# A change to a kernel

A Trainium2 kernel in Tile. Each change is traced through the code before it is run; then its result is given, and at the end why.

## The inputs

From the reference program:

~~~python
D_MODEL = 1024
BATCH = 1
SEQ = 512
DEPTH = 1
CHUNK = 64
D_PLE = 256
D_FF = 2816
D_CONV = 512
CONV_WIDTH = 31
N_HEADS_GLA = 4
D_GLA_K = 256
D_GLA_V = 512
HEAD_K = D_GLA_K // N_HEADS_GLA
HEAD_V = D_GLA_V // N_HEADS_GLA
GATE_RANK = 16
GATE_TAU = 16.0
D_MIX = D_CONV + D_GLA_V
D_IN = 2 * D_CONV + 2 * D_GLA_K + 2 * D_GLA_V + GATE_RANK
EPS = 1e-6
SPLIT_POINTS = (
    D_CONV,
    2 * D_CONV,
    2 * D_CONV + D_GLA_K,
    2 * D_CONV + 2 * D_GLA_K,
    2 * D_CONV + 2 * D_GLA_K + D_GLA_V,
    2 * D_CONV + 2 * D_GLA_K + 2 * D_GLA_V,
)
kernel_name = "hymba_conformer_gla_macaron_block"
_drawn_inputs = setup_inputs
def setup_inputs(seed: int = 0) -> dict:
    key = jax.random.key(seed)
    ks = jax.random.split(key, 24)
    f32 = jnp.float32
    def w(k, shape, fan_in):
        return jax.random.normal(k, shape, f32) * (fan_in ** -0.5)
    def gain(k, shape):
        return 1.0 + 0.05 * jax.random.normal(k, shape, f32)
    def bias(k, shape, scale=0.02):
        return scale * jax.random.normal(k, shape, f32)
    return {
        "x": jax.random.normal(ks[0], (BATCH, SEQ, D_MODEL), f32),
        "p": jax.random.normal(ks[1], (DEPTH, BATCH, SEQ, D_PLE), f32),
        "ffn1_norm": gain(ks[2], (DEPTH, D_MODEL)),
        "ffn1_w_in": w(ks[3], (DEPTH, D_MODEL, 2 * D_FF), D_MODEL),
        "ffn1_w_out": w(ks[4], (DEPTH, D_FF, D_MODEL), D_FF),
        "mix_norm": gain(ks[5], (DEPTH, D_MODEL)),
        "w_in": w(ks[6], (DEPTH, D_MODEL, D_IN), D_MODEL),
        "conv_w": w(ks[7], (DEPTH, CONV_WIDTH, D_CONV), CONV_WIDTH),
        "conv_b": bias(ks[8], (DEPTH, D_CONV)),
        "conv_ln_g": gain(ks[9], (DEPTH, D_CONV)),
        "conv_ln_b": bias(ks[10], (DEPTH, D_CONV)),
        "gate_w_up": w(ks[11], (DEPTH, GATE_RANK, D_GLA_K), GATE_RANK),
        "gate_b": bias(ks[12], (DEPTH, D_GLA_K), 0.1),
        "gla_norm": gain(ks[13], (DEPTH, D_GLA_V)),
        "w_out": w(ks[14], (DEPTH, D_MIX, D_MODEL), D_MIX),
        "ffn2_norm": gain(ks[15], (DEPTH, D_MODEL)),
        "ffn2_w_in": w(ks[16], (DEPTH, D_MODEL, 2 * D_FF), D_MODEL),
        "ffn2_w_out": w(ks[17], (DEPTH, D_FF, D_MODEL), D_FF),
        "ple_norm": gain(ks[18], (DEPTH, D_MODEL)),
        "ple_w_gate": w(ks[19], (DEPTH, D_MODEL, D_MODEL), D_MODEL),
        "ple_w_proj": w(ks[20], (DEPTH, D_PLE, D_MODEL), D_PLE),
        "final_norm": gain(ks[21], (D_MODEL,)),
    }
def setup_inputs(seed=0):
    import zlib
    import numpy as np
    out = dict(_drawn_inputs(seed))
    spreads = {}
    factors = {'conv_b': 4.328,
     'conv_ln_g': 2.813,
     'conv_ln_b': 7.918,
     'gate_b': 4.252,
     'gla_norm': 3.4,
     'ffn2_norm': 3.552,
     'ple_norm': 7.471}
    for name, (base, spread) in spreads.items():
        noise = np.random.default_rng([zlib.crc32(name.encode()), seed]).standard_normal(out[name].shape)
        drawn = base * np.exp(spread * noise) if base else spread * noise
        out[name] = __import__('jax').numpy.asarray(drawn.astype(out[name].dtype))
    for name, factor in factors.items():
        out[name] = (out[name] * factor).astype(out[name].dtype)
    return out
~~~

## The kernel

This version passes the check below.

~~~python
from contextlib import ExitStack
import concourse.bass as bass
import concourse.tile as tile
from concourse import mybir
from concourse.masks import make_identity
from concourse._compat import with_exitstack
F32 = mybir.dt.float32
F32R = mybir.dt.float32r
I32 = mybir.dt.int32
AF = mybir.ActivationFunctionType
ALU = mybir.AluOpType
PSUM = bass.MemoryType.PSUM
P = 128
SEQ = 512
D = 1024
DC = D // P
DFF = 2816
D_CONV = 512
WIDTH = 31
PAD = WIDTH - 1
HK = 64
HV = 128
CH = 64
NCH = SEQ // CH
TB = SEQ // P
RANK = 16
D_PLE = 256
EPS = 1e-6
FFN1_CUTS = ((0, 8), (8, 16), (16, 22))
FFN2_CUTS = ((0, 12), (12, 22))
class Ordered:
    def __init__(self, tc, engine):
        self.tc, self.engine, self.on, self.last = tc, engine, False, None
    def __getattr__(self, name):
        call = getattr(self.engine, name)
        def run(*args, **kwargs):
            inst = call(*args, **kwargs)
            if self.on:
                if self.last is not None:
                    self.behind(inst, self.last)
                self.last = inst
            return inst
        return run
    def behind(self, inst, first):
        self.tc.add_manual_dep(inst.ins, first.ins.name,
                               mybir.DependencyInfo(mybir.DependencyClass.NoSync, mybir.DependencyReason.DATA),
                               reason="order")
@with_exitstack
def block_kernel(ctx: ExitStack, tc: tile.TileContext, a: dict, out: bass.AP):
    nc = tc.nc
    pe, dve, act = (Ordered(tc, e) for e in (nc.tensor, nc.vector, nc.scalar))
    pool = nc.gpsimd
    def in_order(on):
        for e in (pe, dve, act):
            e.on, e.last = on, None
    cp = ctx.enter_context(tc.tile_pool(name="const", bufs=1))
    big = ctx.enter_context(tc.tile_pool(name="big", bufs=1))
    wp = ctx.enter_context(tc.tile_pool(name="w", bufs=1))
    tp = ctx.enter_context(tc.tile_pool(name="tmp", bufs=2))
    pp = ctx.enter_context(tc.tile_pool(name="ps", bufs=8, space=PSUM))
    uid = [0]
    def nm(s):
        uid[0] += 1
        return f"{s}_{uid[0]}"
    NA = 41
    NCV = 4
    def bt(dt=F32, s="a"):
        return big.tile([P, SEQ], dt, tag="A", bufs=NA, name=nm(s))
    def cvt(dt=F32, s="cv"):
        return big.tile([P, SEQ], dt, tag="CV", bufs=NCV, name=nm(s))
    def tmp(s, w=SEQ, dt=F32, bufs=2):
        return tp.tile([P, w], dt, tag=s, bufs=bufs, name=nm(s))
    def bank():
        return pp.tile([P, SEQ], F32, tag="mm", bufs=7, name=nm("ps"))
    def aux():
        return pp.tile([P, SEQ], F32, tag="aux", bufs=1, name=nm("ax"))
    ident = cp.tile([P, P], F32, name="ident")
    make_identity(nc, ident)
    ones = cp.tile([P, 1], F32, name="ones")
    pool.memset(ones, 1.0)
    negh = cp.tile([P, 16], F32, name="negh")
    pool.memset(negh, -0.5)
    vecs = [("ffn1_norm", 8), ("mix_norm", 8), ("ffn2_norm", 8), ("ple_norm", 8),
            ("conv_b", 4), ("conv_ln_g", 4), ("conv_ln_b", 4), ("gate_b", 2), ("gla_norm", 4)]
    nrow = sum(n for _, n in vecs) - 8
    vcols = {}
    def columns(names, n, tile_name, queue):
        row = cp.tile([n, P], F32, name=tile_name + "r")
        col = cp.tile([P, n], F32, name=tile_name)
        r0 = 0
        for name, m in names:
            queue.dma_start(out=row[r0:r0 + m, :], in_=a[name][0].rearrange("(r p) -> r p", p=P))
            for c in range(m):
                vcols[name, c] = col[:, r0 + c:r0 + c + 1]
            r0 += m
        ps = bank()
        pe.transpose(ps[:, 0:n], row, ident[:n, :n])
        return dve.tensor_copy(col, ps[:, 0:n])
    def vec(name, c):
        return vcols[name, c]
    warm = cp.tile([P, 1], F32, name="warm")
    act.copy(warm, ones)
    in_order(True)
    columns(vecs[:1], 8, "vcol1", nc.sync)
    xt = [[None, None] for _ in range(TB)]
    def load_x(e):
        for t in range(TB):
            xt[t][e] = bt(s="x")
            nc.sync.dma_start(out=xt[t][e], in_=a["x"][0, t * P:(t + 1) * P, e * SEQ:(e + 1) * SEQ])
    def split(src, s, alloc=bt):
        hi, lo = alloc(F32R, s + "H"), alloc(F32R, s + "L")
        h_, l_ = hi, lo
        if len(src.shape) == 3:
            h_, l_ = (t.rearrange("p (k c) -> p k c", k=src.shape[1]) for t in (hi, lo))
        act.copy(h_, src)
        dve.tensor_tensor(out=l_, in0=src, in1=h_.bitcast(F32), op=ALU.subtract)
        return hi, lo
    def gsplit(src, g, s):
        hi = bt(F32R, s + "H")
        act.activation(hi, src, AF.Copy, scale=g)
        lo = bt(F32R, s + "L")
        dve.scalar_tensor_tensor(out=lo, in0=src, scalar=g, in1=hi.bitcast(F32),
                                 op0=ALU.mult, op1=ALU.subtract)
        return hi, lo
    def load(src, k0, nk, c0, ncol):
        raw = wp.tile([P, 2048], F32, tag="raw", bufs=2, name=nm("wr"))
        r3 = raw[:, :nk * ncol].rearrange("p (k c) -> p k c", k=nk)
        nc.sync.dma_start(out=r3, in_=src[k0 * P:(k0 + nk) * P, c0:c0 + ncol]
                          .rearrange("(k p) c -> p k c", p=P))
        return r3
    def parts(r3):
        nk, nc_ = r3.shape[1], r3.shape[2]
        hi = wp.tile([P, 1024], F32R, tag="wh", bufs=6, name=nm("wh"))
        lo = wp.tile([P, 1024], F32R, tag="wl", bufs=6, name=nm("wl"))
        h3 = hi[:, :nk * nc_].rearrange("p (k c) -> p k c", k=nk)
        l3 = lo[:, :nk * nc_].rearrange("p (k c) -> p k c", k=nk)
        act.copy(h3, r3)
        dve.tensor_tensor(out=l3, in0=r3, in1=h3.bitcast(F32), op=ALU.subtract)
        return h3, l3
    def weights(src, k0, nk, c0, ncol, cut):
        r3 = load(src, k0, nk, c0, ncol)
        return [parts(r3[:, :, c:c + cut]) for c in range(0, ncol, cut)]
    def weights_k(src, k0, nk, c0):
        r3 = load(src, k0, nk, c0, SEQ)
        return [parts(r3[:, k:k + 2, :]) for k in range(0, nk, 2)]
    def mm3(ps, wh, wl, xh, xl, first, last):
        pe.matmul(ps, wh, xh, start=first, stop=False)
        pe.matmul(ps, wh, xl, start=False, stop=False)
        pe.matmul(ps, wl, xh, start=False, stop=last)
    def ahead(src, c0, ncol):
        r3 = load(src, 0, DC, c0, ncol)
        blocks = []
        for c in range(0, ncol, P):
            w = []
            for k in range(0, DC, 4):
                hi, lo = (bt(F32R, "wa").rearrange("p (k c) -> p k c", k=4) for _ in range(2))
                act.copy(hi, r3[:, k:k + 4, c:c + P])
                dve.tensor_tensor(out=lo, in0=r3[:, k:k + 4, c:c + P], in1=hi.bitcast(F32), op=ALU.subtract)
                w.append((hi, lo))
            blocks.append(w)
        return blocks
    def rows_of(w, k):
        (wh, wl), kk = (w[k // 4], k % 4) if isinstance(w, list) else (w, k)
        return wh[:, kk, :], wl[:, kk, :]
    def zblock(w, x, mid=None):
        ps = bank()
        for k in range(DC):
            if k == 4 and mid is not None:
                mid()
            wh, wl = rows_of(w, k)
            mm3(ps, wh, wl, *x[k], k == 0, k == DC - 1)
        return ps
    def rsqrt_mean(ss, n, w, bufs=3, between=None):
        ms = tmp("ms", 16)[:, :w]
        dve.tensor_scalar(ms, ss, 1.0 / n, EPS, ALU.mult, ALU.add)
        r = tmp("rs0", 16)[:, :w]
        pool.tensor_tensor(out=r, in0=ms, in1=negh[:, :w], op=ALU.pow)
        if between is not None:
            between()
        t = tmp("rs1", 16)[:, :w]
        dve.tensor_tensor(out=t, in0=r, in1=r, op=ALU.mult)
        dve.tensor_tensor(out=t, in0=t, in1=ms, op=ALU.mult)
        dve.tensor_scalar(t, t, -0.5, 1.5, ALU.mult, ALU.add)
        rs = tmp(f"rs{bufs}", 16, bufs=bufs)[:, :w]
        dve.tensor_tensor(out=rs, in0=r, in1=t, op=ALU.mult)
        return rs
    def spread(col, copy=True):
        ps = aux()
        for j in range(TB):
            pe.matmul(ps[:, j * P:(j + 1) * P], col[:, j:j + 1].to_broadcast([P, P]), ident,
                      start=True, stop=True)
        if not copy:
            return ps
        bc = tmp("bc", bufs=3)
        act.copy(bc, ps)
        return bc
    def colsum(srcs):
        ps = aux()
        n = 0
        for s in srcs:
            for j in range(TB):
                pe.matmul(ps[:, n * TB + j:n * TB + j + 1], s[:, j * P:(j + 1) * P], ones,
                          start=True, stop=True)
            n += 1
        if n == 1:
            return ps[:, 0:TB]
        t = tmp("cs", 16)[:, :TB]
        dve.tensor_reduce(out=t, in_=ps[:, :n * TB].rearrange("p (n j) -> p j n", j=TB),
                          axis=mybir.AxisListType.X, op=ALU.add)
        return t
    class Norm:
        def __init__(self):
            self.acc = tmp("sqacc", bufs=1)
            self.n = 0
        def add(self, h):
            if self.n == 0:
                act.activation(self.acc, h, AF.Square)
            else:
                sq = tmp("sq")
                act.activation(sq, h, AF.Square)
                dve.tensor_tensor(out=self.acc, in0=self.acc, in1=sq, op=ALU.add)
            self.n += 1
        def rows(self):
            return rsqrt_mean(colsum([self.acc]), D, TB)
        def finish(self):
            return spread(self.rows())
    ffn1_in = a["ffn1_w_in"][0]
    hT = [big.tile([P, SEQ], F32, tag="H", bufs=DC, name=nm("h")) for _ in range(DC)]
    hg, xps = [], []
    def turn_x(c):
        ps = bank()
        for t in range(TB):
            pe.transpose(ps[:, t * P:(t + 1) * P], xt[t][c // 4][:, (c % 4) * P:(c % 4 + 1) * P], ident)
        xps.append(ps)
    def split_x(c):
        hg.append(gsplit(xps[c], vec("ffn1_norm", c), "hg"))
    def take(ps, w, ks, x, which=(0, 1, 2)):
        for k in ks:
            xh, xl = x[k]
            for i in which:
                pe.matmul(ps, w[i == 2][:, k, :], xl if i == 1 else xh,
                          start=(k == 0 and i == 0), stop=(k == DC - 1 and i == 2))
    ssx = tmp("ssx", 16)
    def square_x(e, ts):
        for t in ts:
            junk = tmp("sq")
            act.activation(junk, xt[t][e], AF.Square, accum_out=ssx[:, 2 * t + e:2 * t + e + 1])
    load_x(0)
    raw_g0 = load(ffn1_in, 0, DC, 0, P)
    load_x(1)
    raw_u0 = load(ffn1_in, 0, DC, DFF, P)
    for c in range(4):
        turn_x(c)
    pg0, pu0 = bank(), bank()
    square_x(0, (0, 1, 2))
    split_x(0)
    split_x(1)
    wg0 = parts(raw_g0)
    raw_g1 = load(ffn1_in, 0, DC, P, P)
    take(pg0, wg0, (0, 1), hg, (0, 1))
    take(pg0, wg0, (0, 1), hg, (2,))
    split_x(2)
    take(pg0, wg0, (2,), hg)
    split_x(3)
    take(pg0, wg0, (3,), hg)
    act.copy(hT[0], xps[0])
    square_x(0, (3,))
    square_x(1, (0, 1))
    dve.tensor_copy(hT[1], xps[1])
    turn_x(4)
    split_x(4)
    turn_x(5)
    take(pg0, wg0, (4,), hg)
    split_x(5)
    act.copy(hT[2], xps[2])
    dve.tensor_copy(hT[3], xps[3])
    wu0 = parts(raw_u0)
    raw_u1 = load(ffn1_in, 0, DC, DFF + P, P)
    turn_x(6)
    take(pg0, wg0, (5,), hg)
    split_x(6)
    turn_x(7)
    take(pu0, wu0, (0, 1), hg)
    take(pg0, wg0, (6,), hg)
    split_x(7)
    take(pu0, wu0, (2, 3), hg)
    take(pg0, wg0, (7,), hg)
    square_x(1, (2, 3))
    take(pu0, wu0, range(4, DC), hg)
    early = (parts(raw_g1), parts(raw_u1))
    for c in range(4, DC, 2):
        act.copy(hT[c], xps[c])
        dve.tensor_copy(hT[c + 1], xps[c + 1])
    def constants():
        columns(vecs[1:], nrow, "vcol", act)
        cwrow = bt(s="cwrow")[0:WIDTH, :]
        act.dma_start(out=cwrow, in_=a["conv_w"][0])
        cw = cp.tile([P, 4 * WIDTH], F32, name="cw")
        ps = bank()
        for c in range(4):
            pe.transpose(ps[:, c * WIDTH:(c + 1) * WIDTH], cwrow[:, c * P:(c + 1) * P], ident[:WIDTH, :WIDTH])
        dve.tensor_copy(cw, ps[:, 0:4 * WIDTH])
        gwu = cp.tile([2 * RANK, 2 * P], F32, name="gwu")
        for i in range(2):
            act.dma_start(out=gwu[i * RANK:(i + 1) * RANK, :], in_=a["gate_w_up"][0])
        mean = cp.tile([P, P], F32, name="mean")
        pool.memset(mean, 1.0 / D_CONV)
        zero = cp.tile([P, HV], F32, name="zero")
        pool.memset(zero, 0.0)
        m1 = cp.tile([P, 4, CH], F32, name="m1")
        m2 = cp.tile([P, 4, CH], F32, name="m2")
        mask = cp.tile([P, 4, CH], I32, name="mask")
        pool.memset(m1, 1.0)
        pool.memset(m2, 1.0)
        pool.affine_select(out=m1, in_=m1, compare_op=ALU.is_gt, fill=0.0, base=0,
                           pattern=[[0, 4], [-1, CH]], channel_multiplier=1)
        pool.affine_select(out=m2, in_=m2, compare_op=ALU.is_gt, fill=0.0, base=-CH,
                           pattern=[[0, 4], [-1, CH]], channel_multiplier=1)
        pool.tensor_copy(mask[0:CH], m1[0:CH])
        pool.tensor_copy(mask[CH:P], m2[CH:P])
        nbias = cp.tile([P, 2], F32, name="nbias")
        for j in range(2):
            dve.tensor_scalar(nbias[:, j:j + 1], vec("gate_b", j), -1.0, None, ALU.mult)
        return cw, gwu, mean, zero, mask, nbias
    made = []
    def first_rows():
        pe.on = False
        s2 = ssx[:, 0:2 * TB].rearrange("p (t e) -> p t e", e=2)
        dve.tensor_tensor(out=ssx[:, 8:8 + TB], in0=s2[:, :, 0], in1=s2[:, :, 1], op=ALU.add)
        made.append(constants())
        in_order(False)
        return spread(rsqrt_mean(ssx[:, 8:8 + TB], D, TB))
    def ffn(w_in, w_out, hg, rows, gname, cuts, early=None, meanwhile={}):
        rsb = None
        norm = Norm()
        nhg = []
        for f0, f1 in cuts:
            acts = []
            for f in range(f0, f1, 2):
                if early is None:
                    wg = weights(w_in, 0, DC, f * P, 2 * P, P)
                    wu = weights(w_in, 0, DC, DFF + f * P, 2 * P, P)
                else:
                    wg, wu = [None, early[0]], [None, early[1]]
                out = [None, None]
                if early is not None:
                    out[0] = pg0, pu0
                    early = None
                for i in range(2):
                    if out[i] is None:
                        out[i] = zblock(wg[i], hg), zblock(wu[i], hg)
                    if rsb is None:
                        out[1] = zblock(wg[1], hg), zblock(wu[1], hg)
                        rsb = rows()
                    pg, pu = out[i]
                    g1 = tmp("g1")
                    dve.tensor_tensor(out=g1, in0=pg, in1=rsb, op=ALU.mult)
                    s = tmp("s")
                    act.activation(s, g1, AF.Silu)
                    u1 = tmp("u1")
                    dve.tensor_tensor(out=u1, in0=pu, in1=rsb, op=ALU.mult)
                    m = tmp("m")
                    dve.tensor_tensor(out=m, in0=u1, in1=s, op=ALU.mult)
                    acts.append(split(m, "act", cvt if f - f0 < 2 else bt))
            nk = (f1 - f0) // 2
            for n in range(0, DC, 2):
                wa = [weights(w_out, f0 + i * nk, nk, n * P, 2 * P, P) for i in range(2)]
                if f1 == cuts[-1][1] and n in meanwhile:
                    meanwhile[n]()
                for i in range(2):
                    ps = bank()
                    for k in range(2 * nk):
                        wh, wl = wa[k // nk][i]
                        mm3(ps, wh[:, k % nk, :], wl[:, k % nk, :], *acts[k],
                            k == 0, k == 2 * nk - 1)
                    h = hT[n + i]
                    dve.scalar_tensor_tensor(out=h, in0=ps, scalar=0.5, in1=h,
                                             op0=ALU.mult, op1=ALU.add)
                    if f1 == cuts[-1][1]:
                        nhg.append(gsplit(h, vec(gname, n + i), "hg"))
                        norm.add(h)
        return nhg, norm
    w_in = a["w_in"][0]
    w_ahead = []
    meanwhile = {2: lambda: w_ahead.append(ahead(w_in, D_CONV, 2 * P)),
                 4: lambda: w_ahead.append(ahead(w_in, 0, 2 * P))}
    hg, norm = ffn(ffn1_in, a["ffn1_w_out"][0], hg, first_rows, "mix_norm", FFN1_CUTS, early, meanwhile)
    cw, gwu, mean, zero, mask, nbias = made[0]
    C_Q, C_K = 2 * D_CONV, 2 * D_CONV + 256
    C_V, C_R, C_G = C_K + 256, C_K + 768, C_K + 1280
    in_order(True)
    def pair(c0):
        r3 = load(w_in, 0, DC, c0, 2 * P)
        return [r3[:, :, i * P:(i + 1) * P] for i in range(2)]
    glu, acc, conv = [], [cvt() for _ in range(4)], []
    def conv_steps(c):
        y, g, tap = acc[c], glu[c], cw[:, c * WIDTH:(c + 1) * WIDTH]
        dve.tensor_scalar(y, g, tap[:, PAD:WIDTH], vec("conv_b", c), ALU.mult, ALU.add)
        yield
        for w in range(PAD):
            late = PAD - w
            dve.scalar_tensor_tensor(out=y[:, late:], in0=g[:, 0:SEQ - late], scalar=tap[:, w:w + 1],
                                     in1=y[:, late:], op0=ALU.mult, op1=ALU.add)
            yield
    turn = [0]
    def taps(n):
        for _ in range(n):
            if not conv:
                return
            i = turn[0] % min(2, len(conv))
            turn[0] += 1
            try:
                next(conv[i])
            except StopIteration:
                conv.pop(i)
    def glu_gate(ps):
        t = tmp("g1")
        dve.tensor_tensor(out=t, in0=ps, in1=rsb, op=ALU.mult)
        sg = tmp("s")
        act.activation(sg, t, AF.Sigmoid)
        return sg
    def glu_value(ps):
        a1 = tmp("u1")
        dve.tensor_tensor(out=a1, in0=ps, in1=rsb, op=ALU.mult)
        return a1
    def glu_out(a1, sg):
        g = bt(s="glu")
        dve.tensor_tensor(out=g, in0=a1, in1=sg, op=ALU.mult)
        glu.append(g)
        conv.append(conv_steps(len(glu) - 1))
    wb, wa = w_ahead
    pb = zblock(wb[0], hg)
    raw_b, raw_a = pair(D_CONV + 2 * P), pair(2 * P)
    graw = wp.tile([P, DC, RANK], F32, tag="graw", bufs=1, name="graw")
    nc.sync.dma_start(out=graw, in_=w_in[:, C_G:C_G + RANK].rearrange("(k p) c -> p k c", p=P))
    gz = bt(s="gz")
    pool.memset(gz, 0.0)
    gw = wp.tile([P, 1024], F32R, tag="wh", bufs=6, name="gw").rearrange("p (k c) -> p k c", k=DC)
    for i in range(2):
        act.copy(gw[:, 4 * i:4 * i + 4, :], gz.rearrange("p (k c) -> p k c", k=4))
    act.copy(gw[:, :, 0:RANK], graw)
    dve.tensor_tensor(out=gw[:, :, RANK:2 * RANK], in0=graw, in1=gw[:, :, 0:RANK].bitcast(F32),
                      op=ALU.subtract)
    w2b = [parts(raw_b[0])]
    pa = zblock(wa[0], hg)
    w2b.append(parts(raw_b[1]))
    rs = rsqrt_mean(colsum([norm.acc]), D, TB)
    mid = []
    pb1 = zblock(wb[1], hg, lambda: mid.append(spread(rs)))
    rsb = mid[0]
    rs2 = tmp("rs2", 16, bufs=1)[:, :TB]
    sg = glu_gate(pb)
    a1 = glu_value(pa)
    w2a = [parts(raw_a[0])]
    glu_out(a1, sg)
    sg = glu_gate(pb1)
    raw_q = pair(C_Q)
    taps(5)
    pa = zblock(wa[1], hg)
    taps(3)
    glu_out(glu_value(pa), sg)
    ps = bank()
    for k in range(DC):
        pe.matmul(ps, gw[:, k, :], hg[k][0], start=(k == 0), stop=False)
        pe.matmul(ps, gw[:, k, :], hg[k][1], start=False, stop=(k == DC - 1))
    glr = bt(s="glr")
    taps(2)
    dve.tensor_tensor(out=glr[0:2 * RANK, :], in0=ps[0:2 * RANK, :], in1=rsb[0:2 * RANK, :], op=ALU.mult)
    w2a.append(parts(raw_a[1]))
    raw_k = pair(C_K)
    pb = zblock(w2b[0], hg)
    taps(6)
    sg = glu_gate(pb)
    pa = zblock(w2a[0], hg)
    wq = [parts(raw_q[0])]
    taps(5)
    glu_out(glu_value(pa), sg)
    pb = zblock(w2b[1], hg)
    wq.append(parts(raw_q[1]))
    raw_v = [load(w_in, 0, 4, C_V, SEQ)]
    taps(6)
    wk = [parts(raw_k[0])]
    sg = glu_gate(pb)
    keep = bt(s="keep")
    pool.memset(keep, 1.0)
    pool.memset(keep.rearrange("p (c t) -> p c t", t=CH)[:, :, 0:1], 0.0)
    gps = []
    for j in range(2):
        ps = bank()
        pe.matmul(ps, gwu[:, j * P:(j + 1) * P], glr[0:2 * RANK, :], start=True, stop=True)
        gps.append(ps)
    pa = zblock(w2a[1], hg)
    mns, exs = [], []
    for j in range(2):
        ab, mn = bt(s="ab"), bt(s="mn")
        act.activation(ab, gps[j], AF.Abs, bias=vec("gate_b", j))
        act.activation(mn, gps[j], AF.Relu, bias=nbias[:, j:j + 1], scale=-1.0)
        mns.append(mn)
        exs.append(ab)
    for ex in exs:
        act.activation(ex, ex, AF.Exp, scale=-1.0)
        act.activation(ex, ex, AF.Ln, bias=1.0)
    cums, epos, eneg, edec, decay, ends = [], [], [], [], [], []
    taps(3)
    for j in range(2):
        dve.tensor_tensor(out=mns[j], in0=mns[j], in1=exs[j], op=ALU.add)
        cum = bt(s="cum")
        dve.tensor_tensor_scan(cum, keep, mns[j], 0.0, op0=ALU.mult, op1=ALU.add)
        en_ = tmp(f"ends{j}", 16, bufs=1)[:, :NCH]
        dve.tensor_scalar(en_, cum.rearrange("p (c t) -> p c t", t=CH)[:, :, CH - 1],
                          -1.0 / 16.0, None, ALU.mult)
        ends.append(en_)
        cums.append(cum)
        ep, en = bt(s="ep"), bt(s="en")
        act.activation(en, cum, AF.Exp, scale=1.0 / 16.0)
        act.activation(ep, cum, AF.Exp, scale=-1.0 / 16.0)
        epos.append(ep)
        eneg.append(en)
        taps(1)
    glu_out(glu_value(pa), sg)
    qdec, qneg, kneg, kpos, kdec = [], [], [], [], []
    def end_decay(j):
        ed = bt(s="ed")
        for c in range(NCH):
            cs = slice(c * CH, (c + 1) * CH)
            act.activation(ed[:, cs], cums[j][:, cs], AF.Exp, bias=ends[j][:, c:c + 1], scale=1.0 / 16.0)
        edec.append(ed)
        dc = cp.tile([P, NCH], F32, name=nm("decay"))
        dve.tensor_copy(dc, epos[j].rearrange("p (c t) -> p c t", t=CH)[:, :, CH - 1])
        decay.append(dc)
    def q_out(j, ps):
        qn, q_a, q_b = bt(s="q"), bt(s="q"), bt(s="q")
        pool.memset(q_b[0:HK, :], 0.0)
        dve.tensor_tensor(out=qn, in0=ps, in1=eneg[j], op=ALU.mult)
        dve.tensor_tensor(out=q_a, in0=ps, in1=epos[j], op=ALU.mult)
        act.copy(q_b[HK:P, :], q_a[HK:P, :])
        pool.memset(q_a[HK:P, :], 0.0)
        qneg.append(qn)
        qdec.extend([q_a, q_b])
    def k_out(j, ps):
        for lst, e in ((kdec, edec), (kneg, eneg), (kpos, epos)):
            t = bt(s="k")
            dve.tensor_tensor(out=t, in0=ps, in1=e[j], op=ALU.mult)
            lst.append(t)
    def vparts(i):
        return parts(raw_v[i // 2][:, 2 * (i % 2):2 * (i % 2) + 2, :])
    q0 = zblock(wq[0], hg)
    wk.append(parts(raw_k[1]))
    raw_v.append(load(w_in, 4, 4, C_V, SEQ))
    end_decay(0)
    taps(5)
    q1 = zblock(wq[1], hg)
    q_out(0, q0)
    wv = [vparts(0)]
    taps(3)
    k0 = zblock(wk[0], hg)
    q_out(1, q1)
    wv.append(vparts(1))
    end_decay(1)
    taps(3)
    k1 = zblock(wk[1], hg)
    k_out(0, k0)
    wv.append(vparts(2))
    taps(2)
    def tokblock(w, t):
        ps = bank()
        ts = slice(t * P, (t + 1) * P)
        for k in range(DC):
            wh, wl = w[k // 2]
            xh, xl = hg[k]
            pe.matmul(ps, xh[:, ts], wh[:, k % 2, :], start=(k == 0), stop=False)
            pe.matmul(ps, xl[:, ts], wh[:, k % 2, :], start=False, stop=False)
            pe.matmul(ps, xh[:, ts], wl[:, k % 2, :], start=False, stop=(k == DC - 1))
        return ps
    vt, kdt = [], []
    dve.tensor_tensor(out=rs2, in0=rs, in1=rs, op=ALU.mult)
    raw_r = [load(w_in, 0, 4, C_R, SEQ)]
    def rparts(i):
        return parts(raw_r[i // 2][:, 2 * (i % 2):2 * (i % 2) + 2, :])
    wr = []
    for t in range(TB):
        if t == 0:
            wv.append(vparts(3))
            raw_r.append(load(w_in, 4, 4, C_R, SEQ))
        ps = tokblock(wv, t)
        if t == 0:
            k_out(1, k1)
        v = bt(s="v")
        act.activation(v, ps, AF.Copy, scale=rs2[:, t:t + 1])
        vt.append(v)
        if t == 0:
            for j in range(2):
                kp = bank()
                for i in range(TB):
                    pe.transpose(kp[:, i * P:(i + 1) * P], kdec[j][:, i * P:(i + 1) * P], ident)
                kd = bt(s="kdt")
                act.copy(kd, kp)
                kdt.append(kd)
        taps(3)
        if t in (1, 2):
            wr.append(rparts(t - 1))
        taps(3)
    sc, states, kvs = [], [[None], [None]], []
    def score(h):
        j, d0 = h // 2, (h % 2) * HK
        s = bt(s="sc").rearrange("p (c t) -> p c t", t=P)
        pool.memset(s, 0.0)
        ps = bank()
        p4 = ps.rearrange("p (u c t) -> p u c t", u=2, t=CH)
        for u, (kk, qq) in enumerate(((kneg[j], qdec[h]), (kpos[j], qneg[j]))):
            for c in range(NCH):
                s0 = (c % 2) * CH
                cs = slice(c * CH, (c + 1) * CH)
                pe.matmul(p4[s0:s0 + CH, u, c // 2, :], kk[d0:d0 + HK, cs], qq[d0:d0 + HK, cs],
                          start=True, stop=True)
        for i in range(2):
            hs = slice(i * CH, (i + 1) * CH)
            act.copy(s[hs, :, hs], p4[hs, 0])
            dve.copy_predicated(s[hs, :, hs], mask[hs], p4[hs, 1])
            taps(1)
        sc.append(s)
    def chunk_sums(j):
        kvb = [bank(), bank()]
        for c in range(NCH - 1):
            s0 = (c % 2) * CH
            for i in range(2):
                h = 2 * j + i
                pe.matmul(kvb[c % 2][i * HK:(i + 1) * HK, (c // 2) * HV:(c // 2 + 1) * HV],
                          kdt[j][s0:s0 + CH, (c // 2) * P + i * HK:(c // 2) * P + (i + 1) * HK],
                          vt[c // 2][s0:s0 + CH, h * HV:(h + 1) * HV], start=True, stop=True)
        kvs.append(kvb)
    def state(j, c):
        st = states[j]
        s4 = st[-1][1] if c % 4 else bt(s="st")
        s = s4[:, (c % 4) * HV:(c % 4 + 1) * HV]
        kv = kvs[j][c % 2][:, (c // 2) * HV:(c // 2 + 1) * HV]
        if c == 0:
            dve.tensor_copy(s, kv)
        else:
            dve.scalar_tensor_tensor(out=s, in0=st[-1][0], scalar=decay[j][:, c:c + 1],
                                     in1=kv, op0=ALU.mult, op1=ALU.add)
        st.append((s, s4))
    score(0)
    chunk_sums(0)
    score(1)
    for c in range(NCH - 1):
        state(0, c)
        if c % 2:
            taps(1)
    chunk_sums(1)
    score(2)
    for c in range(NCH - 1):
        state(1, c)
        if c % 2:
            taps(1)
    score(3)
    wr += [rparts(2), rparts(3)]
    ops = []
    so = tmp("so", 16, bufs=1)
    for t in range(TB):
        ps = bank()
        todo = [(h, None) for h in range(4)]
        todo += [(h, i) for h in range(4) for i in range(2) if t or i or h == 3]
        for n, (h, i) in enumerate(todo):
            vs = slice(h * HV, (h + 1) * HV)
            if i is None:
                pe.matmul(ps[:, vs], sc[h][:, t, :], vt[t][:, vs], start=(n == 0), stop=False)
            else:
                c = 2 * t + i
                pe.matmul(ps[i * CH:(i + 1) * CH, vs], qdec[h][:, c * CH:(c + 1) * CH],
                          states[h // 2][c][0] if c else zero, start=False, stop=(n >= len(todo) - 2))
        junk = tmp("sq")
        for h in range(4):
            vs = slice(h * HV, (h + 1) * HV)
            act.activation(junk[:, vs], ps[:, vs], AF.Square, accum_out=so[:, 4 * t + h:4 * t + h + 1])
        ops.append(ps)
        taps(3)
    by_t = "p (t h) -> p t h"
    so3 = so.rearrange(by_t, h=4)
    dve.tensor_tensor(out=so3, in0=so3, in1=rs2.unsqueeze(2).to_broadcast([P, TB, 4]), op=ALU.mult)
    rso = rsqrt_mean(so, HV * HK, 16, between=lambda: taps(2))
    rso3 = rso.rearrange(by_t, h=4)
    dve.scalar_tensor_tensor(out=rso3, in0=rso3, scalar=HK ** -0.5,
                             in1=rs.unsqueeze(2).to_broadcast([P, TB, 4]), op0=ALU.mult, op1=ALU.mult)
    ytok = []
    for t in range(TB):
        y = bt(s="y")
        for h in range(4):
            vs = slice(h * HV, (h + 1) * HV)
            act.activation(y[:, vs], ops[t][:, vs], AF.Copy, scale=rso[:, 4 * t + h:4 * t + h + 1])
        ytok.append(y)
    mix = [None] * 8
    half = [None] * 8
    def part(ps, w, ks, first, last):
        for k in ks:
            mm3(ps, *rows_of(w, k), *mix[k], first and k == ks[0], last and k == ks[-1])
    def first_part(n, w):
        ps = bank()
        part(ps, w, range(4, 8), True, False)
        half[n] = (w, ps)
    raw_o = [load(a["w_out"][0], 0, DC, n * P, 2 * P) for n in (0, 2)]
    def oparts(n):
        return parts(raw_o[n // 2][:, :, (n % 2) * P:(n % 2 + 1) * P])
    wo = []
    for t in range(TB):
        ps = tokblock(wr, t)
        if t < 2:
            wo.append(oparts(t))
        r = tmp("s")
        act.activation(r, ps, AF.Silu, scale=rs[:, t:t + 1])
        taps(5)
        dve.tensor_tensor(out=ytok[t], in0=ytok[t], in1=r, op=ALU.mult)
    raw_o += [load(a["w_out"][0], 0, DC, n * P, 2 * P) for n in (4, 6)]
    taps(124)
    yps = []
    for h in range(4):
        ps = bank()
        for t in range(TB):
            pe.transpose(ps[:, t * P:(t + 1) * P], ytok[t][:, h * HV:(h + 1) * HV], ident)
        yps.append(ps)
    for h in range(4):
        mix[4 + h] = gsplit(yps[h], vec("gla_norm", h), "yg")
    pbt = [bt(s="ptok") for _ in range(2)]
    ptok = [pbt[t // 2][:, (t % 2) * D_PLE:(t % 2 + 1) * D_PLE] for t in range(TB)]
    for t in range(TB):
        nc.sync.dma_start(out=ptok[t], in_=a["p"][0, 0, t * P:(t + 1) * P, :])
    mub = aux()
    first_part(0, wo[0])
    for c in range(4):
        pe.matmul(mub, mean, acc[c], start=(c == 0), stop=(c == 3))
    wo.append(oparts(2))
    sqs = []
    for c in range(4):
        dve.tensor_tensor(out=acc[c], in0=acc[c], in1=mub, op=ALU.subtract)
        sq = bt(s="lnsq")
        act.activation(sq, acc[c], AF.Square)
        sqs.append(sq)
        if c == 2:
            dve.tensor_tensor(out=sqs[0], in0=sqs[0], in1=sqs[1], op=ALU.add)
    first_part(1, wo[1])
    dve.tensor_tensor(out=sqs[0], in0=sqs[0], in1=sqs[2], op=ALU.add)
    wo.append(oparts(3))
    dve.tensor_tensor(out=sqs[0], in0=sqs[0], in1=sqs[3], op=ALU.add)
    first_part(2, wo[2])
    sums = colsum([sqs[0]])
    rln = rsqrt_mean(sums, D_CONV, TB)
    wo.append(oparts(4))
    first_part(3, wo[3])
    rln = spread(rln, copy=False)
    yc = []
    for c in range(4):
        t = bt(s="yc")
        dve.tensor_tensor(out=t, in0=acc[c], in1=rln, op=ALU.mult)
        act.activation(t, t, AF.Silu, bias=vec("conv_ln_b", c), scale=vec("conv_ln_g", c))
        yc.append(t)
    wo.append(oparts(5))
    for c in range(4):
        mix[c] = split(yc[c], "yc")
    first_part(4, wo[4])
    wo.append(oparts(6))
    first_part(5, wo[5])
    pT = []
    for k in range(2):
        ps = aux()
        for t in range(TB):
            pe.transpose(ps[:, t * P:(t + 1) * P], ptok[t][:, k * P:(k + 1) * P], ident)
        hi, lo = bt(F32R, "pTH"), bt(F32R, "pTL")
        act.copy(hi, ps)
        dve.tensor_tensor(out=lo, in0=ps, in1=hi.bitcast(F32), op=ALU.subtract)
        pT.append((hi, lo))
    first_part(6, wo[6])
    in_order(False)
    norm = Norm()
    nhg = []
    def wout_b(n, w, ps):
        part(ps, w, range(0, 4), False, True)
        h = hT[n]
        dve.tensor_tensor(out=h, in0=ps, in1=h, op=ALU.add)
        nhg.append(gsplit(h, vec("ffn2_norm", n), "hg"))
        norm.add(h)
    for n in range(7):
        wout_b(n, *half[n])
    first_part(7, oparts(7))
    wout_b(7, *half[7])
    hg, norm = ffn(a["ffn2_w_in"][0], a["ffn2_w_out"][0], nhg, norm.finish, "ple_norm", FFN2_CUTS)
    rs = None
    gfin = [bt(s="gfin") for _ in range(2)]
    for i in range(2):
        nc.gpsimd.dma_start(out=gfin[i], in_=a["final_norm"][i * SEQ:(i + 1) * SEQ].partition_broadcast(P))
    hf = [bt(s="hf") for _ in range(TB)]
    ssf = tmp("ssf", 16, bufs=1)
    for e in range(2):
        es = slice(e * SEQ, (e + 1) * SEQ)
        (wph, wpl), = weights(a["ple_w_proj"][0], 0, 2, e * SEQ, SEQ, SEQ)
        wg = [weights(a["ple_w_gate"][0], 2 * i, 2, e * SEQ, SEQ, SEQ)[0] for i in range(4)]
        for t in range(TB):
            ts = slice(t * P, (t + 1) * P)
            pt, pq, ps = bank(), bank(), bank()
            for k in range(2):
                xh, xl = pT[k]
                pe.matmul(pq, xh[:, ts], wph[:, k, :], start=(k == 0), stop=False)
                pe.matmul(pq, xl[:, ts], wph[:, k, :], start=False, stop=False)
                pe.matmul(pq, xh[:, ts], wpl[:, k, :], start=False, stop=(k == 1))
            ppr = tmp("u1")
            act.copy(ppr, pq)
            for c in range(4):
                pe.transpose(pt[:, c * P:(c + 1) * P], hT[4 * e + c][:, ts], ident)
            for k in range(DC):
                wh, wl = wg[k // 2]
                xh, xl = hg[k]
                pe.matmul(ps, xh[:, ts], wh[:, k % 2, :], start=(k == 0), stop=False)
                pe.matmul(ps, xl[:, ts], wh[:, k % 2, :], start=False, stop=False)
                pe.matmul(ps, xh[:, ts], wl[:, k % 2, :], start=False, stop=(k == DC - 1))
            if rs is None:
                rs = norm.rows()
            sg = tmp("s")
            act.activation(sg, ps, AF.Sigmoid, scale=rs[:, t:t + 1])
            dve.tensor_tensor(out=sg, in0=sg, in1=ppr, op=ALU.mult)
            hn = hf[t] if e == 0 else tmp("g1")
            dve.tensor_tensor(out=hn, in0=pt, in1=sg, op=ALU.add)
            junk = tmp("sq")
            act.activation(junk, hn, AF.Square, accum_out=ssf[:, 2 * t + e:2 * t + e + 1])
            if e == 0:
                continue
            st = tmp("st", 16)
            dve.tensor_tensor(out=st[:, 0:1], in0=ssf[:, 2 * t:2 * t + 1],
                              in1=ssf[:, 2 * t + 1:2 * t + 2], op=ALU.add)
            rf = rsqrt_mean(st[:, 0:1], D, 1)
            for i, hh in enumerate((hf[t], hn)):
                y = tmp("m")
                gs = slice(i * SEQ, (i + 1) * SEQ)
                dve.scalar_tensor_tensor(out=y, in0=hh, scalar=rf, in1=gfin[i],
                                         op0=ALU.mult, op1=ALU.mult)
                nc.sync.dma_start(out=out[0, ts, gs], in_=y)
_INS = ["x", "p", "ffn1_norm", "ffn1_w_in", "ffn1_w_out", "mix_norm", "w_in", "conv_w", "conv_b",
        "conv_ln_g", "conv_ln_b", "gate_w_up", "gate_b", "gla_norm", "w_out", "ffn2_norm",
        "ffn2_w_in", "ffn2_w_out", "ple_norm", "ple_w_gate", "ple_w_proj", "final_norm"]
def kernel(**inputs):
    import numpy as np
    import concourse.bacc as bacc
    from concourse.bass_utils import run_bass_kernel_spmd
    nc = bacc.Bacc("TRN2", target_bir_lowering=False, num_devices=1)
    arrays, aps = {}, {}
    for name in _INS:
        v = np.ascontiguousarray(inputs[name])
        arrays[f"in_{name}"] = v
        aps[name] = nc.dram_tensor(f"in_{name}", v.shape, mybir.dt.from_np(v.dtype), kind="ExternalInput").ap()
    out = nc.dram_tensor("out", (1, SEQ, D), F32, kind="ExternalOutput").ap()
    with tile.TileContext(nc) as tc:
        block_kernel(tc, aps, out)
    r = run_bass_kernel_spmd(nc, [arrays], core_ids=[0])
    return r.results[0]["out"]
~~~

## The check

Each version is built for the chip and then run in the instruction-level simulator with its race detector on. The run must end, and the outputs must be finite and agree with the reference within bounds. A version can fail by a data race, a semaphore race, a deadlock, NaN or inf, wrong values, a read of memory that it has not written, or a refusal by the build. The simulator fills memory that was never written with NaN and refuses most reads of bytes that still belong to an earlier tile. Tile gives a tile its slot at its first write; tiles of one tag take their slots in the order in which the code first writes them, while other ready work may be reordered; a deadlock over slots is found when the kernel is built.

## Change 1, to the kernel above

~~~diff
--- before.py
+++ after.py
@@ -128,15 +128,20 @@
         nc.sync.dma_start(out=r3, in_=src[k0 * P:(k0 + nk) * P, c0:c0 + ncol]
                           .rearrange("(k p) c -> p k c", p=P))
         return r3
-    def parts(r3):
+    def high(r3):
         nk, nc_ = r3.shape[1], r3.shape[2]
         hi = wp.tile([P, 1024], F32R, tag="wh", bufs=6, name=nm("wh"))
         lo = wp.tile([P, 1024], F32R, tag="wl", bufs=6, name=nm("wl"))
         h3 = hi[:, :nk * nc_].rearrange("p (k c) -> p k c", k=nk)
         l3 = lo[:, :nk * nc_].rearrange("p (k c) -> p k c", k=nk)
         act.copy(h3, r3)
+        return h3, l3, r3
+    def low(w):
+        h3, l3, r3 = w
         dve.tensor_tensor(out=l3, in0=r3, in1=h3.bitcast(F32), op=ALU.subtract)
         return h3, l3
+    def parts(r3):
+        return low(high(r3))
     def weights(src, k0, nk, c0, ncol, cut):
         r3 = load(src, k0, nk, c0, ncol)
         return [parts(r3[:, :, c:c + cut]) for c in range(0, ncol, cut)]
@@ -149,19 +154,17 @@
         pe.matmul(ps, wl, xh, start=False, stop=last)
     def ahead(src, c0, ncol):
         r3 = load(src, 0, DC, c0, ncol)
-        blocks = []
-        for c in range(0, ncol, P):
-            w = []
-            for k in range(0, DC, 4):
-                hi, lo = (bt(F32R, "wa").rearrange("p (k c) -> p k c", k=4) for _ in range(2))
-                act.copy(hi, r3[:, k:k + 4, c:c + P])
-                dve.tensor_tensor(out=lo, in0=r3[:, k:k + 4, c:c + P], in1=hi.bitcast(F32), op=ALU.subtract)
-                w.append((hi, lo))
-            blocks.append(w)
-        return blocks
+        return [[low(w) for w in high4(r3[:, :, c:c + P])] for c in range(0, ncol, P)]
+    def high4(r3):
+        w = []
+        for k in range(0, DC, 4):
+            hi, lo = (bt(F32R, "wa").rearrange("p (k c) -> p k c", k=4) for _ in range(2))
+            act.copy(hi, r3[:, k:k + 4])
+            w.append((hi, lo, r3[:, k:k + 4]))
+        return w
     def rows_of(w, k):
-        (wh, wl), kk = (w[k // 4], k % 4) if isinstance(w, list) else (w, k)
-        return wh[:, kk, :], wl[:, kk, :]
+        part, kk = (w[k // 4], k % 4) if isinstance(w, list) else (w, k)
+        return part[0][:, kk, :], part[1][:, kk, :]
     def zblock(w, x, mid=None):
         ps = bank()
         for k in range(DC):
@@ -429,8 +432,8 @@
         glu.append(g)
         conv.append(conv_steps(len(glu) - 1))
     wb, wa = w_ahead
-    pb = zblock(wb[0], hg)
     raw_b, raw_a = pair(D_CONV + 2 * P), pair(2 * P)
+    pb0 = zblock(wb[0], hg)
     graw = wp.tile([P, DC, RANK], F32, tag="graw", bufs=1, name="graw")
     nc.sync.dma_start(out=graw, in_=w_in[:, C_G:C_G + RANK].rearrange("(k p) c -> p k c", p=P))
     gz = bt(s="gz")
@@ -439,47 +442,52 @@
     for i in range(2):
         act.copy(gw[:, 4 * i:4 * i + 4, :], gz.rearrange("p (k c) -> p k c", k=4))
     act.copy(gw[:, :, 0:RANK], graw)
+    w2b = [high(raw_b[0]), high(raw_b[1])]
+    w2a = [high(raw_a[0]), high(raw_a[1])]
     dve.tensor_tensor(out=gw[:, :, RANK:2 * RANK], in0=graw, in1=gw[:, :, 0:RANK].bitcast(F32),
                       op=ALU.subtract)
-    w2b = [parts(raw_b[0])]
-    pa = zblock(wa[0], hg)
-    w2b.append(parts(raw_b[1]))
-    rs = rsqrt_mean(colsum([norm.acc]), D, TB)
+    low(w2b[0])
+    low(w2b[1])
+    raw_q = pair(C_Q)
     mid = []
-    pb1 = zblock(wb[1], hg, lambda: mid.append(spread(rs)))
-    rsb = mid[0]
+    pa0 = zblock(wa[0], hg, lambda: mid.append(colsum([norm.acc])))
+    rs = rsqrt_mean(mid[0], D, TB, between=lambda: low(w2a[0]))
+    rsb = spread(rs)
     rs2 = tmp("rs2", 16, bufs=1)[:, :TB]
-    sg = glu_gate(pb)
-    a1 = glu_value(pa)
-    w2a = [parts(raw_a[0])]
-    glu_out(a1, sg)
+    dve.tensor_tensor(out=rs2, in0=rs, in1=rs, op=ALU.mult)
+    wq = [high(raw_q[0])]
+    pb1 = zblock(wb[1], hg)
+    sg = glu_gate(pb0)
+    v = glu_value(pa0)
+    low(w2a[1])
+    raw_k = pair(C_K)
+    glu_out(v, sg)
+    taps(3)
     sg = glu_gate(pb1)
-    raw_q = pair(C_Q)
-    taps(5)
-    pa = zblock(wa[1], hg)
-    taps(3)
-    glu_out(glu_value(pa), sg)
+    pa1 = zblock(wa[1], hg)
+    low(wq[0])
+    taps(4)
+    glu_out(glu_value(pa1), sg)
     ps = bank()
     for k in range(DC):
         pe.matmul(ps, gw[:, k, :], hg[k][0], start=(k == 0), stop=False)
         pe.matmul(ps, gw[:, k, :], hg[k][1], start=False, stop=(k == DC - 1))
     glr = bt(s="glr")
-    taps(2)
+    taps(3)
     dve.tensor_tensor(out=glr[0:2 * RANK, :], in0=ps[0:2 * RANK, :], in1=rsb[0:2 * RANK, :], op=ALU.mult)
-    w2a.append(parts(raw_a[1]))
-    raw_k = pair(C_K)
     pb = zblock(w2b[0], hg)
-    taps(6)
+    wq.append(high(raw_q[1]))
+    taps(7)
     sg = glu_gate(pb)
     pa = zblock(w2a[0], hg)
-    wq = [parts(raw_q[0])]
+    wk = [high(raw_k[0])]
+    low(wq[1])
+    raw_v = [load(w_in, 0, 4, C_V, SEQ)]
     taps(5)
     glu_out(glu_value(pa), sg)
     pb = zblock(w2b[1], hg)
-    wq.append(parts(raw_q[1]))
-    raw_v = [load(w_in, 0, 4, C_V, SEQ)]
+    low(wk[0])
     taps(6)
-    wk = [parts(raw_k[0])]
     sg = glu_gate(pb)
     keep = bt(s="keep")
     pool.memset(keep, 1.0)
@@ -495,13 +503,13 @@
         ab, mn = bt(s="ab"), bt(s="mn")
         act.activation(ab, gps[j], AF.Abs, bias=vec("gate_b", j))
         act.activation(mn, gps[j], AF.Relu, bias=nbias[:, j:j + 1], scale=-1.0)
+        act.activation(ab, ab, AF.Exp, scale=-1.0)
+        act.activation(ab, ab, AF.Ln, bias=1.0)
         mns.append(mn)
         exs.append(ab)
-    for ex in exs:
-        act.activation(ex, ex, AF.Exp, scale=-1.0)
-        act.activation(ex, ex, AF.Ln, bias=1.0)
+    wk.append(high(raw_k[1]))
     cums, epos, eneg, edec, decay, ends = [], [], [], [], [], []
-    taps(3)
+    taps(4)
     for j in range(2):
         dve.tensor_tensor(out=mns[j], in0=mns[j], in1=exs[j], op=ALU.add)
         cum = bt(s="cum")
@@ -542,49 +550,55 @@
             t = bt(s="k")
             dve.tensor_tensor(out=t, in0=ps, in1=e[j], op=ALU.mult)
             lst.append(t)
-    def vparts(i):
-        return parts(raw_v[i // 2][:, 2 * (i % 2):2 * (i % 2) + 2, :])
+    def rows4(raw, i):
+        return raw[i // 2][:, 2 * (i % 2):2 * (i % 2) + 2, :]
     q0 = zblock(wq[0], hg)
-    wk.append(parts(raw_k[1]))
+    low(wk[1])
     raw_v.append(load(w_in, 4, 4, C_V, SEQ))
+    wv = [high(rows4(raw_v, i)) for i in range(2)]
     end_decay(0)
     taps(5)
     q1 = zblock(wq[1], hg)
     q_out(0, q0)
-    wv = [vparts(0)]
-    taps(3)
+    low(wv[0])
+    low(wv[1])
+    raw_r = [load(w_in, 0, 4, C_R, SEQ)]
+    wv.append(high(rows4(raw_v, 2)))
+    end_decay(1)
+    taps(2)
     k0 = zblock(wk[0], hg)
     q_out(1, q1)
-    wv.append(vparts(1))
-    end_decay(1)
-    taps(3)
+    wv.append(high(rows4(raw_v, 3)))
+    taps(5)
     k1 = zblock(wk[1], hg)
     k_out(0, k0)
-    wv.append(vparts(2))
+    low(wv[2])
+    low(wv[3])
+    raw_r.append(load(w_in, 4, 4, C_R, SEQ))
     taps(2)
     def tokblock(w, t):
         ps = bank()
         ts = slice(t * P, (t + 1) * P)
         for k in range(DC):
-            wh, wl = w[k // 2]
+            wh, wl = w[k // 2][:2]
             xh, xl = hg[k]
             pe.matmul(ps, xh[:, ts], wh[:, k % 2, :], start=(k == 0), stop=False)
             pe.matmul(ps, xl[:, ts], wh[:, k % 2, :], start=False, stop=False)
             pe.matmul(ps, xh[:, ts], wl[:, k % 2, :], start=False, stop=(k == DC - 1))
         return ps
-    vt, kdt = [], []
-    dve.tensor_tensor(out=rs2, in0=rs, in1=rs, op=ALU.mult)
-    raw_r = [load(w_in, 0, 4, C_R, SEQ)]
-    def rparts(i):
-        return parts(raw_r[i // 2][:, 2 * (i % 2):2 * (i % 2) + 2, :])
-    wr = []
+    vt, kdt, wr = [], [], []
     for t in range(TB):
-        if t == 0:
-            wv.append(vparts(3))
-            raw_r.append(load(w_in, 4, 4, C_R, SEQ))
         ps = tokblock(wv, t)
         if t == 0:
+            wr += [high(rows4(raw_r, i)) for i in range(2)]
             k_out(1, k1)
+            taps(5)
+        elif t == 1:
+            low(wr[0])
+            low(wr[1])
+            taps(4)
+        else:
+            taps(8)
         v = bt(s="v")
         act.activation(v, ps, AF.Copy, scale=rs2[:, t:t + 1])
         vt.append(v)
@@ -596,10 +610,6 @@
                 kd = bt(s="kdt")
                 act.copy(kd, kp)
                 kdt.append(kd)
-        taps(3)
-        if t in (1, 2):
-            wr.append(rparts(t - 1))
-        taps(3)
     sc, states, kvs = [], [[None], [None]], []
     def score(h):
         j, d0 = h // 2, (h % 2) * HK
@@ -654,7 +664,7 @@
         if c % 2:
             taps(1)
     score(3)
-    wr += [rparts(2), rparts(3)]
+    wr += [high(rows4(raw_r, i)) for i in (2, 3)]
     ops = []
     so = tmp("so", 16, bufs=1)
     for t in range(TB):
@@ -674,7 +684,9 @@
             vs = slice(h * HV, (h + 1) * HV)
             act.activation(junk[:, vs], ps[:, vs], AF.Square, accum_out=so[:, 4 * t + h:4 * t + h + 1])
         ops.append(ps)
-        taps(3)
+        if t in (1, 2):
+            low(wr[t + 1])
+        taps(2)
     by_t = "p (t h) -> p t h"
     so3 = so.rearrange(by_t, h=4)
     dve.tensor_tensor(out=so3, in0=so3, in1=rs2.unsqueeze(2).to_broadcast([P, TB, 4]), op=ALU.mult)
@@ -699,18 +711,18 @@
         part(ps, w, range(4, 8), True, False)
         half[n] = (w, ps)
     raw_o = [load(a["w_out"][0], 0, DC, n * P, 2 * P) for n in (0, 2)]
-    def oparts(n):
-        return parts(raw_o[n // 2][:, :, (n % 2) * P:(n % 2 + 1) * P])
-    wo = []
+    def ohigh(n):
+        return (high4 if n in (4, 5) else high)(raw_o[n // 2][:, :, (n % 2) * P:(n % 2 + 1) * P])
+    wo = [ohigh(0), ohigh(1)]
     for t in range(TB):
         ps = tokblock(wr, t)
-        if t < 2:
-            wo.append(oparts(t))
         r = tmp("s")
         act.activation(r, ps, AF.Silu, scale=rs[:, t:t + 1])
+        if t < 2:
+            low(wo[t])
         taps(5)
         dve.tensor_tensor(out=ytok[t], in0=ytok[t], in1=r, op=ALU.mult)
-    raw_o += [load(a["w_out"][0], 0, DC, n * P, 2 * P) for n in (4, 6)]
+    raw_o.append(load(a["w_out"][0], 0, DC, 4 * P, 2 * P))
     taps(124)
     yps = []
     for h in range(4):
@@ -725,10 +737,10 @@
     for t in range(TB):
         nc.sync.dma_start(out=ptok[t], in_=a["p"][0, 0, t * P:(t + 1) * P, :])
     mub = aux()
-    first_part(0, wo[0])
     for c in range(4):
         pe.matmul(mub, mean, acc[c], start=(c == 0), stop=(c == 3))
-    wo.append(oparts(2))
+    first_part(0, wo[0])
+    wo += [ohigh(2), ohigh(3)]
     sqs = []
     for c in range(4):
         dve.tensor_tensor(out=acc[c], in0=acc[c], in1=mub, op=ALU.subtract)
@@ -737,27 +749,31 @@
         sqs.append(sq)
         if c == 2:
             dve.tensor_tensor(out=sqs[0], in0=sqs[0], in1=sqs[1], op=ALU.add)
+    low(wo[2])
+    dve.tensor_tensor(out=sqs[0], in0=sqs[0], in1=sqs[2], op=ALU.add)
+    dve.tensor_tensor(out=sqs[0], in0=sqs[0], in1=sqs[3], op=ALU.add)
     first_part(1, wo[1])
-    dve.tensor_tensor(out=sqs[0], in0=sqs[0], in1=sqs[2], op=ALU.add)
-    wo.append(oparts(3))
-    dve.tensor_tensor(out=sqs[0], in0=sqs[0], in1=sqs[3], op=ALU.add)
+    low(wo[3])
+    raw_o.append(load(a["w_out"][0], 0, DC, 6 * P, 2 * P))
+    wo += [ohigh(4), ohigh(5)]
     first_part(2, wo[2])
-    sums = colsum([sqs[0]])
-    rln = rsqrt_mean(sums, D_CONV, TB)
-    wo.append(oparts(4))
+    rln = rsqrt_mean(colsum([sqs[0]]), D_CONV, TB, between=lambda: low(wo[4][0]))
+    low(wo[4][1])
     first_part(3, wo[3])
     rln = spread(rln, copy=False)
+    wo.append(ohigh(6))
     yc = []
     for c in range(4):
         t = bt(s="yc")
         dve.tensor_tensor(out=t, in0=acc[c], in1=rln, op=ALU.mult)
         act.activation(t, t, AF.Silu, bias=vec("conv_ln_b", c), scale=vec("conv_ln_g", c))
         yc.append(t)
-    wo.append(oparts(5))
+    low(wo[5][0])
+    low(wo[5][1])
     for c in range(4):
         mix[c] = split(yc[c], "yc")
     first_part(4, wo[4])
-    wo.append(oparts(6))
+    low(wo[6])
     first_part(5, wo[5])
     pT = []
     for k in range(2):
@@ -780,7 +796,9 @@
         norm.add(h)
     for n in range(7):
         wout_b(n, *half[n])
-    first_part(7, oparts(7))
+    w7 = ohigh(7)
+    low(w7)
+    first_part(7, w7)
     wout_b(7, *half[7])
     hg, norm = ffn(a["ffn2_w_in"][0], a["ffn2_w_out"][0], nhg, norm.finish, "ple_norm", FFN2_CUTS)
     rs = None
~~~

### Trace

1. The diff, hunk by hunk.
- `parts` becomes `high` (ACT copy into a "wh" tile) and `low` (DVE subtract into a "wl" tile); both tags have 6 slots.
- `ahead` goes through `high4`, with tag "A" tiles (41 slots) and order hi, hi, lo, lo; `rows_of` indexes `part[0]`, `part[1]`.
- GLU start: `pair` moves ahead of `pb0`; four `high` calls come early; `colsum` runs inside `zblock(wa[0])`, `spread` after it; `rs2` is written early.
- Remaining projections: highs, lows, loads (tag "raw", 2 slots) and taps move.
- Gates: Exp and Ln go per j.
- q/k/v: `end_decay(1)` moves before `q_out(1)`; `rows4` replaces `vparts`/`rparts`.
- `tokblock` takes `[:2]`; the `wr` lows move to t == 1 and into the `ops` loop.
- Output: `ohigh`, with blocks 4 and 5 in tag "A"; the fourth `raw_o` load comes later; `mub` precedes `first_part(0)`.

2. Do the tuple shapes still unpack? `high` returns `h3, l3, r3`, and `zblock`, `part` reach it through `rows_of`, which takes elements 0 and 1. `tokblock` slices `[:2]`. `ffn`, `take` and the PLE stage unpack results of `parts` or `weights`, which end in `low` and have two elements. `wo[4]`, `wo[5]` are lists of two triples, so k = 4 gives `w[1]`, row 0. `high4` is defined after `ahead`, but `ahead` is first called inside `ffn`. Shapes agree: `r3[:, k:k + 4]` of an already cut [128, 8, 128] is [128, 4, 128].

3. Is any low half read before `low` wrote it? In code order: w2b both before `pa0`; w2a[0] in the `between` of `rsqrt_mean`, w2a[1] before `pa1`, used later. `low(wq[0])` follows `pa1`; `low(wq[1])` and `low(wk[0])` precede `q0`, `k0`; `low(wk[1])` follows `q0` and precedes `k1`. wv[0], wv[1] come after `q1`; wv[2], wv[3] after `k1`; all before `tokblock(wv, 0)`. wr[0], wr[1] at t == 1; `low(wr[t + 1])` for t = 1, 2 gives wr[2], wr[3]. wo[0], wo[1] for t < 2; wo[2] precedes `first_part(1)`; wo[3] precedes `first_part(2)`; wo[4] both halves precede `first_part(3)`; wo[5] precedes `first_part(4)`; wo[6] precedes `first_part(5)`; w7 precedes `first_part(7, w7)`. Every block has its low.

4. Can "raw" with 2 slots close a cycle, now that reads are delayed to `low`? Tile N needs every reader of N-2. raw_q follows `low(w2b[1])`. raw_k follows `low(w2a[1])`. raw_v[0] follows `low(wq[1])`; raw_v[1] follows `low(wk[1])`. raw_r[0] follows `low(wv[1])`; raw_r[1] follows `low(wv[3])`. The first two raw_o loads follow the wr lows. The third follows `low(wo[1])`, the fourth `low(wo[3])`. Each load therefore stands after the last reader it displaces.

5. Does "wh" run out, with highs so early? First writes: gw, w2b0, w2b1, w2a0, w2a1, wq0 fill six. Number 7, wq1, needs gw; its gate matmuls precede `pb = zblock(w2b[0])`, after which `wq.append(high(raw_q[1]))` stands. wk0 needs w2b0, just used. wk1 needs w2a0, used before w2b1: its zblock precedes the gates. wv0, wv1 need w2b1, w2a1: both zblocks precede `q0`. wv2 follows `q1` and needs wq0; wv3 follows `k0` and needs wq1. wr0, wr1 need wk0, wk1: after `k1`. wr2, wr3 need wv0, wv1, past after the token loop. wo0, wo1 need wv2, wv3. wo2, wo3 need wr0, wr1, past after the second token loop. wo6, w7 need wr2, wr3. "wl" lacks gw and so has one more slot of slack; its lows come in the same sequence. All waits point backwards in code order, which the chained PE, DVE and ACT streams also follow.

6. Does "A" exceed 41? At the start hg 16 plus ahead 16 is 32; gz comes after wb[0] is released, 29. After pa0, pb1, pa1: hg alone, plus glu. Gate stage: hg 16, glu 3, keep, ab/mn 4, then cum/ep/en 6, at most 31. `end_decay(1)` early: hg 16, glu 4, cum 1, ep/en 4, ed 1, q 3 is 29, then ed1 makes 30. With q and k tiles it reaches 35. Before the scores: hg 16, glu 2, qn 2, qdec 4, kneg/kpos 4, kdt 2, v 4 is 34; score(3) peaks at 37 with 4 states and 4 sc.
Of the new eight "wa" tiles, the four with rows 0 to 3 live into `wout_b`: pT 4, mix 16, wo[4]/wo[5] 4 is 24, and nhg adds two per n, giving 32 at n = 3. At n = 4 the matmuls of `wout_b(4)` release two before `gsplit`: 32. At n = 7: 20 + 16 = 36. In FFN2 the first cut holds pT 4, nhg 16 and 10 splits outside `cvt`, 20 tiles: 40, and mix is gone by then. The tag holds.

7. PSUM: does "aux" with one slot block PE? `colsum` inside `pa0` is read by the first DVE op of `rsqrt_mean`; `spread(rs)` follows and is copied by ACT. PE stalls at the spread for rs, whose DVE chain needs the earlier colsum, the `pow` that `rsqrt_mean` runs on GPSIMD, and `low(w2a[0])`, whose raw_a and high are already issued. Later the order mub, colsum, spread, pT transposes is kept, and each predecessor's readers stand earlier. "mm": pb0, pa0, pb1 are live together, three of seven; gates hold at most pb, two gps and pa. The halves 0 to 6 take seven with yps already consumed by `gsplit`, and half 7 comes after `wout_b(0..6)`. Interleaving colsum in aux with pa0's group touches another bank, so the `first_mm` clearing the Trainium skill's PSUM page describes, a bank by quadrant, does not reach pa0.

8. Are moved values written before use? `rs2` is written right after `spread(rs)`, read by v and `so3`. `glu_gate(pb0)` follows `rsb`. `sg` for pb1 is reassigned after `glu_out(v, sg)`. `end_decay(1)` reads `cums[1]`, `ends[1]`, both from the gate loop. `ab` gets Abs, Exp, Ln in that order per j, on one chained engine with Tile's dependencies. `rows4(raw_v, 2)` follows the second raw_v load; `ohigh(6)` follows the fourth raw_o.

9. Do the moved taps leave the convolution short? Four generators need at most 4 × 31 writes plus 4 ends, 128 steps; `taps(124)` with dozens already spent drains them before `mub`.

10. Operands: the lows are the same subtract with F32R output as before, and no new op goes to GPSIMD or PSUM writes. Weighing: the riskiest change is the early `high` calls against six "wh" slots, closed by the gate matmuls standing before `wq.append(high(raw_q[1]))`; next the held A tiles, with a peak of 40. No fault was found, so the version is expected to end with the same arithmetic and pass.

Verdict before the run: it passes the check (chance of passing: 90 in 100).

### Result

The version passed the check.

## Why change 1 passed

A near version deadlocked:

~~~text
DeadlockException: Deadlock detected!
Tile wh_746_4084 (needed by I-4086, InstTensorCopy from kernel.py::37) is waiting for a slot of tag 'wh' of pool 'w' (bufs=6); all of that tag's slots are held by wh_695_3782, wh_697_3785, wh_725_3995, wh_727_3998, wh_734_4031, wh_736_4034.
Tile ax_765_4152 (needed by I-4153, InstMatmult from kernel.py::37) is waiting for a slot of tag 'aux' of pool 'ps' (bufs=1); all of that tag's slots are held by ax_762_4143.
Tile wr_802_4361 (needed by I-4362, InstDMACopy from kernel.py::128) is waiting for a slot of tag 'raw' of pool 'w' (bufs=2); all of that tag's slots are held by wr_708_3924, wr_797_4351.
[cut]
~~~

From that version to this one (the hunks that bear on the fault; 3 others are left out):

~~~diff
--- before.py
+++ after.py
@@ -155,14 +155,12 @@
     def ahead(src, c0, ncol):
         r3 = load(src, 0, DC, c0, ncol)
-        blocks = []
-        for c in range(0, ncol, P):
-            w = []
-            for k in range(0, DC, 4):
-                hi, lo = (bt(F32R, "wa").rearrange("p (k c) -> p k c", k=4) for _ in range(2))
-                act.copy(hi, r3[:, k:k + 4, c:c + P])
-                dve.tensor_tensor(out=lo, in0=r3[:, k:k + 4, c:c + P], in1=hi.bitcast(F32), op=ALU.subtract)
-                w.append((hi, lo))
-            blocks.append(w)
-        return blocks
+        return [[low(w) for w in high4(r3[:, :, c:c + P])] for c in range(0, ncol, P)]
+    def high4(r3):
+        w = []
+        for k in range(0, DC, 4):
+            hi, lo = (bt(F32R, "wa").rearrange("p (k c) -> p k c", k=4) for _ in range(2))
+            act.copy(hi, r3[:, k:k + 4])
+            w.append((hi, lo, r3[:, k:k + 4]))
+        return w
     def rows_of(w, k):
         part, kk = (w[k // 4], k % 4) if isinstance(w, list) else (w, k)
@@ -715,5 +713,5 @@
     raw_o = [load(a["w_out"][0], 0, DC, n * P, 2 * P) for n in (0, 2)]
     def ohigh(n):
-        return high(raw_o[n // 2][:, :, (n % 2) * P:(n % 2 + 1) * P])
+        return (high4 if n in (4, 5) else high)(raw_o[n // 2][:, :, (n % 2) * P:(n % 2 + 1) * P])
     wo = [ohigh(0), ohigh(1)]
     for t in range(TB):
~~~

The weak place is `ohigh`. Each w_out block stays live until `wout_b`, because `half[n] = (w, ps)` keeps rows 0 to 3 for later. So wo0, wo1, ... cannot leave "wh" early.

In the near version every block used `high`. Counting names, its wh_695/697 are wo0, wo1, wh_725/727 wo2, wo3, wh_734/736 wo4, wo5; they fill all six slots, and the waiting wh_746 is wo6. A slot comes free only after `wout_b(0)`, which needs `mix[0]` to `mix[3]`. Their ACT work, the Silu calls and the copies in `split(yc[c], "yc")`, stands behind wo6's copy in the chain that `Ordered` builds. That closes the cycle. By the same count, ax_762 is the first pT bank, whose ACT copy is also behind wo6, so ax_765 waits; wr_708 is the fourth w_out load, still needed by block 7.

Here `(high4 if n in (4, 5) else high)` puts blocks 4 and 5 in tag "A". wo6 then takes wr2's slot, free after the second token loop. "A" affords the eight tiles: with the four of rows 4 to 7 released after `first_part(4)` and `first_part(5)`, it is 4 + 16 + 4 + 8 = 32 of 41 at n = 3.

The earlier passing kernel called `oparts(6)` after the mix splits, with `wout_b` unchained, so its ACT chain did not close this cycle. The rule is the six-slot tag plus chained ACT order, from code and message.

On a chip. No chip run of this version is shown, and a pass in the simulator leaves that open.

The trace in hindsight. The forecast was right. Step 5 decided it: its slot sequence gives wo6 and w7 the places of wr2 and wr3, with wo4 and wo5 absent from "wh"; step 6 pays for them in "A" and recounts to 32, 32, 36 and 40. No conclusion is false, but counts of step 6 run high, harmlessly: by code order the q and k tiles reach about 33, not 35, and n = 7 holds at most 34, not 36, because the last readers of `mix`, the matmuls of `wout_b(7)`, come before its `gsplit`. Step 10 ranked the early `high` calls against gw as riskiest, while the near version's run shows the w_out blocks were the tight place; step 5 did not spell out that wo0 to wo3 are held until `wout_b`. The result settles the slot doubts of steps 4 to 7 for the build and the simulator.

To carry over. When a weight split is moved earlier in a chained engine order, count the blocks still held for a later second use against the tag's slots, and check whether the work that frees the oldest one stands behind the new copy on the same chain.
